# Placement of the query-transposing pieces inside the turns of the second layer's stick-breaking attention loop

A Trainium2 kernel in Tile, reviewed for correctness before it was run.

## The reference

~~~python
import math
import jax, jax.numpy as jnp
from jax import lax
import numpy as np
D_MODEL = 2048
BATCH = 1
SEQ = 512
DEPTH = 2
HEAD_DIM = 128
N_HEADS_A = D_MODEL // HEAD_DIM
N_KV_A = 4
ROT_DIM = HEAD_DIM // 4
IDX_HEADS = 16
IDX_DIM = 64
IDX_ROT = IDX_DIM // 4
TOPK_MAX = 256
N_HEADS_B = D_MODEL // HEAD_DIM
N_KV_B = 4
BLOCK_Q = 128
PLE_DIM = 256
ROPE_THETA = 500000.0
LN_EPS = 1e-5
N_A_LAYERS = DEPTH // 2
N_B_LAYERS = DEPTH - N_A_LAYERS
ALPHA = (2.0 * DEPTH) ** 0.25
BETA = (8.0 * DEPTH) ** -0.25
WIDTH_A = N_HEADS_A * HEAD_DIM
KVW_A = N_KV_A * HEAD_DIM
SPLITS_A = tuple(int(c) for c in np.cumsum([WIDTH_A, KVW_A, KVW_A, WIDTH_A, IDX_HEADS * IDX_DIM, IDX_DIM]))
COLS_A = WIDTH_A + 2 * KVW_A + WIDTH_A + IDX_HEADS * IDX_DIM + IDX_DIM + IDX_HEADS
WIDTH_B = N_HEADS_B * HEAD_DIM
KVW_B = N_KV_B * HEAD_DIM
kernel_name = "yoco_dsa_stickbreaking_deepnorm_ple"
def layer_norm(x, g, b):
    xf = x.astype(jnp.float32)
    mu = jnp.mean(xf, axis=-1, keepdims=True)
    var = jnp.mean(jnp.square(xf - mu), axis=-1, keepdims=True)
    y = (xf - mu) * lax.rsqrt(var + LN_EPS) * g.astype(jnp.float32) + b.astype(jnp.float32)
    return y.astype(x.dtype)
def partial_rope(x, positions, rot_dim):
    half = rot_dim // 2
    inv = 1.0 / (ROPE_THETA ** (jnp.arange(half, dtype=jnp.float32) / half))
    ang = positions.astype(jnp.float32)[..., None] * inv
    cos = jnp.cos(ang)[:, :, None, :]
    sin = jnp.sin(ang)[:, :, None, :]
    xr = x[..., :rot_dim].astype(jnp.float32)
    x1, x2 = xr[..., :half], xr[..., half:]
    rot = jnp.concatenate([x1 * cos - x2 * sin, x1 * sin + x2 * cos], axis=-1)
    return jnp.concatenate([rot.astype(x.dtype), x[..., rot_dim:]], axis=-1)
def to_blocks(a):
    b, s = a.shape[0], a.shape[1]
    return jnp.swapaxes(a.reshape((b, s // BLOCK_Q, BLOCK_Q) + a.shape[2:]), 0, 1)
def from_blocks(a):
    a = jnp.swapaxes(a, 0, 1)
    return a.reshape((a.shape[0], a.shape[1] * a.shape[2]) + a.shape[3:])
def mixer_a(x, w_in, w_o, positions):
    b, s, _ = x.shape
    proj = x @ w_in
    q, k, v, gate, iq, ik, iw = jnp.split(proj, SPLITS_A, axis=-1)
    q = partial_rope(q.reshape(b, s, N_HEADS_A, HEAD_DIM), positions, ROT_DIM)
    k = partial_rope(k.reshape(b, s, N_KV_A, HEAD_DIM), positions, ROT_DIM)
    v = v.reshape(b, s, N_KV_A, HEAD_DIM)
    iq = partial_rope(iq.reshape(b, s, IDX_HEADS, IDX_DIM), positions, IDX_ROT)
    ik = partial_rope(ik.reshape(b, s, 1, IDX_DIM), positions, IDX_ROT)[:, :, 0, :]
    n_sel = min(TOPK_MAX, s // 4)
    groups = N_HEADS_A // N_KV_A
    key_pos = jnp.arange(s, dtype=jnp.int32)
    idx_scale = (IDX_DIM ** -0.5) * (IDX_HEADS ** -0.5)
    starts = jnp.arange(s // BLOCK_Q, dtype=jnp.int32) * BLOCK_Q
    def block_fn(args):
        qb, iqb, iwb, start = args
        t = start + jnp.arange(BLOCK_Q, dtype=jnp.int32)
        dots = jnp.einsum('bqhd,bsd->bqhs', iqb, ik).astype(jnp.float32)
        iscore = jnp.einsum('bqhs,bqh->bqs', jax.nn.relu(dots), iwb.astype(jnp.float32)) * idx_scale
        causal = key_pos[None, :] <= t[:, None]
        iscore = jnp.where(causal[None], iscore, -jnp.inf)
        _, idx = lax.top_k(iscore, n_sel)
        ksel = jax.vmap(lambda kk, ii: kk[ii])(k, idx)
        vsel = jax.vmap(lambda vv, ii: vv[ii])(v, idx)
        qg = qb.reshape(b, BLOCK_Q, N_KV_A, groups, HEAD_DIM)
        logits = jnp.einsum('bqngd,bqknd->bqngk', qg, ksel).astype(jnp.float32) * (HEAD_DIM ** -0.5)
        valid = idx <= t[None, :, None]
        logits = jnp.where(valid[:, :, None, None, :], logits, -jnp.inf)
        wts = jax.nn.softmax(logits, axis=-1).astype(v.dtype)
        o = jnp.einsum('bqngk,bqknd->bqngd', wts, vsel)
        return o.reshape(b, BLOCK_Q, WIDTH_A)
    o = from_blocks(lax.map(block_fn, (to_blocks(q), to_blocks(iq), to_blocks(iw), starts)))
    return (o * jax.nn.silu(gate)) @ w_o
def shared_kv(x, w_kv):
    b, s, _ = x.shape
    k, v = jnp.split(x @ w_kv, [KVW_B], axis=-1)
    return k.reshape(b, s, N_KV_B, HEAD_DIM), v.reshape(b, s, N_KV_B, HEAD_DIM)
def mixer_b(x, w_in, w_o, k, v):
    b, s, _ = x.shape
    q, gate = jnp.split(x @ w_in, [WIDTH_B], axis=-1)
    q = q.reshape(b, s, N_HEADS_B, HEAD_DIM)
    groups = N_HEADS_B // N_KV_B
    key_pos = jnp.arange(s, dtype=jnp.int32)
    starts = jnp.arange(s // BLOCK_Q, dtype=jnp.int32) * BLOCK_Q
    def block_fn(args):
        qb, start = args
        t = start + jnp.arange(BLOCK_Q, dtype=jnp.int32)
        qg = qb.reshape(b, BLOCK_Q, N_KV_B, groups, HEAD_DIM)
        z = jnp.einsum('bqngd,bsnd->bngqs', qg, k).astype(jnp.float32) * (HEAD_DIM ** -0.5)
        strict = key_pos[None, :] < t[:, None]
        log_om = jnp.where(strict, -jax.nn.softplus(z), 0.0)
        suffix = lax.cumsum(log_om, axis=log_om.ndim - 1, reverse=True) - log_om
        a = jnp.where(strict, jnp.exp(jax.nn.log_sigmoid(z) + suffix), 0.0)
        o = jnp.einsum('bngqs,bsnd->bqngd', a.astype(v.dtype), v)
        return o.reshape(b, BLOCK_Q, WIDTH_B)
    o = from_blocks(lax.map(block_fn, (to_blocks(q), starts)))
    return (o * jax.nn.silu(gate)) @ w_o
def per_layer_embed(x, p_i, w_p, w_g):
    return (p_i @ w_p) * jax.nn.sigmoid(x @ w_g)
def setup_inputs(seed: int = 0) -> dict:
    key = jax.random.key(seed)
    ks = jax.random.split(key, 12)
    nrm = jax.random.normal
    x = nrm(ks[0], (BATCH, SEQ, D_MODEL), jnp.float32)
    p = nrm(ks[1], (DEPTH, BATCH, SEQ, PLE_DIM), jnp.float32)
    positions = jnp.broadcast_to(jnp.arange(SEQ, dtype=jnp.int32)[None, :], (BATCH, SEQ))
    w_in_a = nrm(ks[2], (N_A_LAYERS, D_MODEL, COLS_A), jnp.float32) * D_MODEL ** -0.5
    w_o_a = nrm(ks[3], (N_A_LAYERS, WIDTH_A, D_MODEL), jnp.float32) * (WIDTH_A ** -0.5 * BETA)
    w_kv_b = nrm(ks[4], (D_MODEL, 2 * KVW_B), jnp.float32) * D_MODEL ** -0.5
    w_in_b = nrm(ks[5], (N_B_LAYERS, D_MODEL, 2 * WIDTH_B), jnp.float32) * D_MODEL ** -0.5
    w_o_b = nrm(ks[6], (N_B_LAYERS, WIDTH_B, D_MODEL), jnp.float32) * (WIDTH_B ** -0.5 * BETA)
    ln_g = 1.0 + 0.02 * nrm(ks[7], (DEPTH, D_MODEL), jnp.float32)
    ln_b = 0.02 * nrm(ks[8], (DEPTH, D_MODEL), jnp.float32)
    w_ple = nrm(ks[9], (DEPTH, PLE_DIM, D_MODEL), jnp.float32) * PLE_DIM ** -0.5
    w_ple_gate = nrm(ks[10], (DEPTH, D_MODEL, D_MODEL), jnp.float32) * D_MODEL ** -0.5
    return {"x": x, "p": p, "positions": positions, "w_in_a": w_in_a, "w_o_a": w_o_a,
            "w_kv_b": w_kv_b, "w_in_b": w_in_b, "w_o_b": w_o_b, "ln_g": ln_g, "ln_b": ln_b,
            "w_ple": w_ple, "w_ple_gate": w_ple_gate}
def reference(x, p, positions, w_in_a, w_o_a, w_kv_b, w_in_b, w_o_b, ln_g, ln_b, w_ple, w_ple_gate):
    k_sh, v_sh = None, None
    for i in range(DEPTH):
        if i < N_A_LAYERS:
            h = mixer_a(x, w_in_a[i], w_o_a[i], positions)
        else:
            if i == N_A_LAYERS:
                k_sh, v_sh = shared_kv(x, w_kv_b)
            j = i - N_A_LAYERS
            h = mixer_b(x, w_in_b[j], w_o_b[j], k_sh, v_sh)
        x = layer_norm(ALPHA * x + h, ln_g[i], ln_b[i])
        x = x + per_layer_embed(x, p[i], w_ple[i], w_ple_gate[i])
    return x
_drawn_inputs = setup_inputs
def setup_inputs(seed=0):
    import zlib
    import numpy as np
    out = dict(_drawn_inputs(seed))
    spreads = {}
    factors = {}
    for name, (base, spread) in spreads.items():
        noise = np.random.default_rng([zlib.crc32(name.encode()), seed]).standard_normal(out[name].shape)
        drawn = base * np.exp(spread * noise) if base else spread * noise
        out[name] = __import__('jax').numpy.asarray(drawn.astype(out[name].dtype))
    for name, factor in factors.items():
        out[name] = (out[name] * factor).astype(out[name].dtype)
    return out
~~~

## The kernel before

This version passed the check below.

Parts that the change does not touch are left out, as marked.

~~~python
import math
from collections import deque
from contextlib import ExitStack
import concourse.bass as bass
import concourse.tile as tile
from concourse import mybir
from concourse._compat import with_exitstack
from concourse.masks import make_identity
F32 = mybir.dt.float32
F32R = mybir.dt.float32r
I32 = mybir.dt.int32
AF = mybir.ActivationFunctionType
ALU = mybir.AluOpType
PSUM = bass.MemoryType.PSUM
DRAM = bass.MemoryType.DRAM
T = 512
H = T // 2
D = 2048
NK = D // 128
NSEL = 128
ALPHA = 4.0 ** 0.25
HSCALE = 128.0 ** -0.5
FILL = -3.0e38
GONE = -3.4e38
MASK = -1.0e30
C_Q, C_K, C_V, C_G, C_IQ, C_IK = 0, 2048, 2560, 3072, 5120, 6144
# ... lines 27 to 31 left out
TWO_PI_PARTS = []
# ... lines 33 to 75 left out
):
# ... lines 77 to 101 left out
    top = ctx.enter_context(tc.tile_pool(name="top", bufs=1))
    ctx.enter_context(tc.tile_pool(name="edge", bufs=1, side="right")).tile([128, 24], F32, name="edge")
    dram = ctx.enter_context(tc.tile_pool(name="dram", bufs=1, space=DRAM))
    psum = ctx.enter_context(tc.tile_pool(name="psum", bufs=1, space=PSUM))
    ctx.enter_context(tc.manual_schedule(engines={nc.tensor.engine}))
    shift = [0]
    def bank(i, name="ps"):
        return psum.tile([128, 512], F32, name=name, tag=f"bank{(i + shift[0]) % 8}")
# ... lines 110 to 116 left out
    ident = top.tile([128, 128], F32, name="ident")
    make_identity(nc, ident)
    lnc = top.tile([128, 2, 2, NK], F32, name="lnc")
    neg = top.tile([128, 128], F32R, name="neg")
    tri = top.tile([128, 128], F32R, name="tri")
    XH = [top.tile([128, T], F32R, name=f"xh{k}") for k in range(NK)]
    XL = [top.tile([128, T], F32R, name=f"xl{k}") for k in range(NK)]
    F = [top.tile([128, 4, T], F32, name=f"f{c}") for c in range(4)]
# ... lines 125 to 149 left out
    def next_raw():
        while sent[0] < len(units) and len(raws) < (6 if homes and sent[0] in kv_units else 2 if sent[0] == 3 else 4 if 5 < sent[0] < 24 else 3):
            lent = kv_units.get(sent[0], 0)
            if sent[0] in first_units:
                raw = x_places[first_units[sent[0]] % 2]
            elif homes and lent % 2:
                raw = homes[lent // 2 % 3]
            else:
                raw = top.tile([128, 2, 512], F32, name="raw", tag="raw", bufs=3)
# ... lines 159 to 220 left out
    def weight_parts():
        return tuple(top.tile([128, 512], F32R, name=n, tag=n, bufs=3) for n in ("wh", "wl"))
# ... lines 223 to 293 left out
    def plain_stream(*jobs):
        return Ahead(plain_items(jobs), 2)
    def gemm_w(items, get, banks, n=512, order=range(NK)):
        for i, kb in enumerate(order):
            wh, wl = next(items)
            x = get(kb)
            for j, out in enumerate(banks):
                a, b = j * 128, min(n, (j + 1) * 128)
                mm3(out[: b - a], (wh[:, a:b], wl[:, a:b]), x, i == 0, i == len(order) - 1)
                yield
    PAIRED = [(c, k) for k in range(4) for c in (0, 1)] + [(c, k) for c in (0, 1) for k in range(4, 8)]
    def gemm_two(items, get, two):
        for c, k2 in PAIRED:
            for kb in (2 * k2, 2 * k2 + 1):
                wh, wl = next(items)
                for j, out in enumerate(two[c]):
                    a, b = j * 128, (j + 1) * 128
                    mm3(out, (wh[:, a:b], wl[:, a:b]), get(kb), kb == 0, kb == NK - 1)
                    yield
    def gemm_close(items, out):
# ... lines 314 to 324 left out
        for w, x, kb in rest:
            mm3(b, w, [part[:, t] for part in x], False, kb == NK - 1)
            yield
    def gemm_x(items, get, banks):
        for kb in range(NK):
            w = next(items)
            xh, xl = get(kb)
            for t, out in enumerate(banks):
                s = slice(t * 128, (t + 1) * 128)
# ... lines 334 to 336 left out
    def paced(fn, *args):
        was, pinned[0] = pinned[0], True
        fn(*args)
        pinned[0] = was
    def strictly(fn, *args):
        was, pinned[0] = pinned[0], 2
        fn(*args)
# ... lines 344 to 359 left out
    def strassen_items(widths, wp, places=None):
        units = [n for n in widths for _ in range(NK // 2)]
        made = [0]
        def prepare(n):
# ... lines 364 to 368 left out
            st = places[(made[0] - 1) // 8 * 2 + made[0] % 2] if places else wp.tile([128, 4 * H], F32, name="st", tag="st", bufs=2)
# ... lines 370 to 374 left out
        for u, n in enumerate(units, 1):
# ... lines 376 to 380 left out
            for j in range(rows):
                wh = top.tile([128, 512], F32R, name="wh", tag="wh", bufs=3)
                wl = top.tile([128, 512], F32R, name="wl", tag="wl", bufs=3)
                sh = wp.tile([128, 4, 128], F32R, name="sh", tag="sh", bufs=3)
                sl = wp.tile([128, 4, 128], F32R, name="sl", tag="sl", bufs=3)
# ... lines 386 to 393 left out
    def added_items(src, columns, places, wp, sent_ahead):
# ... lines 395 to 410 left out
        for u in range(n):
# ... lines 412 to 416 left out
            for j in range(2):
                wh = top.tile([128, 512], F32R, name="wh", tag="wh", bufs=3)
                wl = top.tile([128, 512], F32R, name="wl", tag="wl", bufs=3)
                sh = wp.tile([128, 4, 128], F32R, name="sh", tag="sh", bufs=3)
                sl = wp.tile([128, 4, 128], F32R, name="sl", tag="sl", bufs=3)
# ... lines 422 to 428 left out
    def kv_items(room, first, later, third=None):
# ... lines 430 to 434 left out
        def parts(src):
# ... lines 436 to 440 left out
            else:
                pair = [
                    room[1].tile([128, 4, 128], F32R, name=n, tag=n, bufs=3).rearrange("p a n -> p (a n)")
# ... lines 444 to 451 left out
        for _ in range(2 if third is None else 0):
            st = room[1].tile([128, 4 * H], F32, name="st", tag="st", bufs=2)
# ... lines 454 to 477 left out
    def gemm_quarters(items, products):
        for k in range(NK // 2):
            for get, outs in products:
                pinned[0] = True
                w = next(items)
                pinned[0] = False
                h, l = get(k)
                for j, out in enumerate(outs):
                    s = slice(j * 128, (j + 1) * 128)
# ... lines 487 to 528 left out
    def combine(wp, M, dst, u=None):
        m1, m2, m6, m7, m5, m3, m4 = M
        if u is None:
            u = wp.tile([128, 2, H], F32, name="u", tag="u", bufs=1)
# ... lines 533 to 571 left out
    def combine_last(wp, M, dst):
        m1, m2, m6, m7, m5, m3, m4 = M
        u = wp.tile([128, 2, H], F32, name="u", tag="u", bufs=1)
# ... lines 575 to 605 left out
    def c3_tiles(wp, k):
        big = wp.tile([128, 6 * k, H], F32R, name=f"c{k}")
        spots.extend(big[:, 2 * n : 2 * n + 2].rearrange("p a t -> p (a t)") for n in range(3 * k))
        return [(big[:, n : n + 6 : 2], big[:, n + 1 : n + 6 : 2]) for n in range(0, 6 * k, 6)]
    PAIRS = [n for k in range(8) for n in (k, k + 8)]
# ... lines 611 to 635 left out
    PARTS = [512, 512, 512, 256, 256]
    LAST_PARTS = [512, 512, 512, 256, 128, 128]
    BLOCKS = (
# ... lines 639 to 645 left out
    SEVENS = (1, 2)
# ... lines 647 to 665 left out
    x2 = dram.tile([D, T], F32, name="x2")
    held = [dram.tile([128, 4, T], F32, name=f"held{i}") for i in range(2)]
# ... lines 668 to 687 left out
    def rope_tables(wk, Ct, St, inv, sgn, posf):
        ang = wk.tile([128, T], F32, name="ang", tag="ang", bufs=2)
        kk = wk.tile([128, T], F32, name="kk", tag="kk", bufs=2)
# ... lines 691 to 710 left out
    turned_keys = [dram.tile([128, 4, 128], F32, name=f"kd{g}") for g in range(4)]
# ... lines 712 to 729 left out
    ss = tc.tile_pool
    pa_ = ExitStack()
    pa = pa_.enter_context(ss(name="pa", bufs=1))
    am = [pa.tile([128, 128 * (i + 1)], F32, name=f"am{i}") for i in range(4)]
    pq_ = ExitStack()
    pq = pq_.enter_context(ss(name="pq", bufs=1))
    Cq = pq.tile([128, T], F32, name="Cq")
    Sq = pq.tile([128, T], F32, name="Sq")
    flat = [f.rearrange("p a (h t) -> p (a h) t", h=2) for f in F]
    SUMS = [tuple(f[:, k] for f in flat[1:]) for k in range(8)]
    T1 = [[f[:, k] for k in range(8)] for f in (flat[0], flat[3])]
    CA = []
    swapped = []
    held_t1 = dram.tile([128, 4, T], F32, name="heldt1")
    waiting = deque()
    held_g = {g: dram.tile([4, 128, 4, 128], F32, name=f"heldg{g}") for g in (1, 2)}
    held_q = [dram.tile([128, 4, T], F32, name=f"heldq{g}") for g in range(3)]
# ... lines 747 to 752 left out
    keys = ip.tile([128, 2, T], F32, name="ik")
    rls = ip.tile([128, 3, T], F32, name="rl")
    x_places.extend((keys, rls[:, 0:2]))
    Ci = ip.tile([128, T], F32, name="Ci")
    Si = ip.tile([128, T], F32, name="Si")
    B1 = ip.tile([128, T], F32R, name="B1")
    B2 = ip.tile([128, T], F32R, name="B2")
    iws = ip.tile([128, 4, 16], F32, name="iws")
    stacks = {}
    rc = ip.tile([128, 32], F32, name="rc")[:, :4]
    posi = Si.bitcast(I32)
    posf = ip.tile([128, T], F32, name="posf")
    LATE = T - NSEL
    late = slice(NSEL, T)
    def index_piece(c, j, rw):
        sa = ip.tile([128, LATE], F32R, name=f"sa{c}{j}")
        sb = ip.tile([128, LATE], F32R, name=f"sb{c}{j}")
        stacks[8 * c + 2 * j], stacks[8 * c + 2 * j + 1] = sa, sb
        def turn():
            sw = ip.tile([128, LATE], F32, name="isw", tag="isw", bufs=2)
# ... lines 773 to 782 left out
    def index_chunk(c, banks):
        for j in range(4):
            rw = ip.tile([128, LATE], F32, name="irw", tag="irw", bufs=6)
            act.activation(rw, banks[j], AF.Copy)
            index_piece(c, j, rw)
    def signs():
        trf = ip.tile([128, 128], F32, name="trf")
# ... lines 790 to 833 left out
    def topk(i):
        w = 128 * (i + 1)
        wk = pq.tile([128, T], F32, name="wk", tag="wk", bufs=1)[:, :w]
        m8 = pq.tile([128, 8], F32, name="m8", tag="m8", bufs=2)
# ... lines 838 to 869 left out
    def turned_rows(packed, back, view=lambda x: x, table=lambda x: x):
        sw = pq.tile([128, T], F32, name="sw", tag="sw", bufs=1)
# ... lines 872 to 882 left out
    def packed_rows():
        return pq.tile([128, T], F32, name="rp", tag="rp", bufs=1)
    def queries(g, where):
# ... lines 886 to 892 left out
        pieces = turned_rows(packed, lambda h: F[g][0:32, h])
        bg.insert(at, lambda: [piece() for piece in pieces])
        bg.insert(at + 1, lambda: nc.gpsimd.dma_start(held_q[g], F[g]))
    def both():
# ... lines 897 to 911 left out
    ca = pc_.enter_context(ss(name="ca", bufs=1, side="right")).tile([128, 48, H], F32R, name="ca")
    CA.extend([ca[:, 16 * i + 8 * part : 16 * i + 8 * part + 8] for part in range(2)] for i in range(3))
    sp = pc_.enter_context(ss(name="spa", bufs=1, side="right"))
    u, t3, t4, t5, kx = (sp.tile([128, 2, T], F32, name=n) for n in ("u", "t3", "t4", "t5", "kx"))
# ... lines 916 to 987 left out
    KP = packed_rows()
# ... lines 989 to 1046 left out
    M = product_banks(7)
# ... lines 1048 to 1106 left out
    spare_u = pq.tile([128, T], F32, name="wk", tag="wk", bufs=1).rearrange("p (j t) -> p j t", j=2)
# ... lines 1108 to 1111 left out
    K = [tuple(pkv.tile([128, T], F32R, name=f"k{s}{g}") for s in "hl") for g in range(4)]
    V = [tuple(pkv.tile([128, 512], F32R, name=f"v{s}{t}") for s in "hl") for t in range(4)]
    shift[0] = 6
    def split_query(g, h):
        q = tuple(pkv.tile([128, T], F32R, name=f"q{s}", tag=f"q{s}", bufs=4) for s in "hl")
# ... lines 1117 to 1127 left out
    Q = {}
    pb_ = ExitStack()
    pb = pb_.enter_context(ss(name="pb", bufs=1))
    P = {}
    def following_query(g, h):
        Q[g + 1, h] = split_query(g + 1, h)
    def scores(g, i):
        w = 128 * (i + 1)
        s = slice(i * 128, w)
        sm = pb.tile([128, 4, 4], F32, name="sm", tag="sm", bufs=2)
        P[i] = pb.tile([128, 4, 384 + 128 * (i % 2)], F32, name="p", tag=f"p{i % 2}")
# ... lines 1139 to 1159 left out
    class Apply:
# ... lines 1161 to 1163 left out
        def turn(self):
# ... lines 1165 to 1167 left out
            parts = tuple(pb.tile([128, 512], F32R, name=f"p{x}", tag=f"p{x}", bufs=2) for x in "hl")
# ... lines 1169 to 1223 left out
    ORDERS = (
# ... lines 1225 to 1229 left out
    OTHERS = {
# ... lines 1231 to 1258 left out
    for g in range(4):
        for i in range(4):
            following = scores(g, i + 1) if i < 3 else scores(g + 1, 0) if g < 3 else iter(())
            order = OTHERS.get((g, i), ORDERS[i])
            beside(order, following, Apply(g, i))
            run(following)
# ... lines 1265 to 1280 left out
    def finish_layer(layer, resid, last, keep, early, ahead):
# ... lines 1282 to 1284 left out
        op = op_.enter_context(tc.tile_pool(name=f"op{layer}", bufs=1))
        So, cen = (op.tile([128, T], F32, name=n) for n in ("So", "cen"))
        uv = op.tile([128, 6, H], F32, name="uv")
        os = os_.enter_context(tc.tile_pool(name=f"os{layer}", bufs=1))
        four = [os.tile([128, 8, H], F32R, name=f"c{k}") for k in range(8)]
        four = [(c[:, 0:4], c[:, 4:8]) for c in four]
        def parts_of(src):
            parts = tuple(lp.tile([128, T], F32R, name=n, tag=n, bufs=2) for n in ("th", "tl"))
# ... lines 1293 to 1301 left out
        def square(n):
# ... lines 1303 to 1305 left out
            sq = lp.tile([128, T], F32, name="sq", tag="sq", bufs=2)
# ... lines 1307 to 1375 left out
        for c in SEVENS:
            M = product_banks(3 - c)
# ... lines 1378 to 1402 left out
        E8 = [
            kept.enter_context(tc.tile_pool(name=f"e{i}{layer}", bufs=1, side="right")).tile([128, 4, T], F32, name=f"E{i}")
# ... lines 1405 to 1407 left out
        if layer:
            gp = fp_.enter_context(tc.tile_pool(name="gp", bufs=1, side="right"))
        np_ = ExitStack()
        fp = (np_ if layer else fp_).enter_context(tc.tile_pool(name=f"fp{layer}", bufs=1, side="right"))
        E = {n: e[:, j] for e, part in zip(E8, BLOCKS[layer]) for j, n in enumerate(part)}
        if not layer:
            E.update({n: fp.tile([128, T], F32, name=f"e{n}") for part in BLOCKS[layer][2:] for n in part})
        S = fp.tile([128, T], F32, name="S")
        rs = fp.tile([128, T], F32, name="rs")
        lp_ = ExitStack()
        lp = lp_.enter_context(tc.tile_pool(name=f"ln{layer}", bufs=1, side="right"))
        Qs = lp.tile([128, T], F32, name="Qs")
        if layer:
            staged = [lp.tile([128, 4, T], F32, name=f"E{i}") for i in (2, 3)]
            E.update({4 * i + j: e[:, j] for i, e in zip((2, 3), staged) for j in range(4)})
        praw = lp.tile([128, 2, T], F32, name="praw")
# ... lines 1424 to 1438 left out
        PT = [[lp.tile([128, T], F32R, name=f"pt{x}{a}") for x in "hl"] for a in range(2)]
# ... lines 1440 to 1499 left out
        C = []
        def gate_sums():
            C.extend(c3_tiles(fp_.enter_context(tc.tile_pool(name="pg", bufs=1)), 8))
            tp = np_.enter_context(tc.tile_pool(name="tp", bufs=1, side="right"))
            for k in range(8):
                t = tp.tile([128, 4, H], F32, name="tf", tag="tf", bufs=2)
# ... lines 1506 to 1508 left out
        def last_gate(gitems, gemm, two):
            tc.keep_in_program_order(nc.scalar.preload_act_table_set("sigmoid_and_others"))
            def some():
                return gp.tile([128, T], F32, name="sg", tag="sg", bufs=4)
# ... lines 1513 to 1542 left out
            sw = np_.enter_context(tc.tile_pool(name="sw", bufs=1, side="right"))
# ... lines 1544 to 1552 left out
            M = product_banks(6)
# ... lines 1554 to 1560 left out
            M = [four[i // 2][:, i % 2 : i % 2 + 1] for i in range(7)]
# ... lines 1562 to 1620 left out
        with tc.tile_pool(name=f"pe{layer}", bufs=1, side="right") as ep:
            places = deque((S, rs))
            kv_room.append([[ep.tile([128, T], F32R, name=f"e{x}{n}") for x in "hl"] for n in range(2)])
# ... lines 1624 to 1631 left out
            for c, (n, where) in enumerate(plan):
                part = BLOCKS[0][c]
                for j, b in enumerate(banks):
# ... lines 1635 to 1637 left out
                    elif j % 2:
                        bg.extend(lambda n=n: store(n, 1) for n in part)
                bg.extend(early.get(c, ()))
                if not n:
                    break
# ... lines 1643 to 1659 left out
    def first_sums(E8):
        shared.extend(E8)
        for k in (4, 3):
            C3.extend(c3_tiles(pc_.enter_context(tc.tile_pool(name=f"pc{k}", bufs=1)), k))
        flat, first = (e.rearrange("p n t -> p (n t)") for e in E8)
        TF.extend(flat[:, n : n + 3 * H].rearrange("p (i t) -> p i t", i=3) for n in (0, 2 * T))
        T1.extend(first[:, n * H : (n + 1) * H] for n in range(8))
        return {c: [piece for k in ks for piece in sums_of(k)] for c, ks in ((1, range(4)), (2, (4, 5)), (3, (6,)))}
    def half_build(n, first):
        t = slice(first, first + H)
# ... lines 1670 to 1693 left out
    C3.extend(c3_tiles(pc_.enter_context(tc.tile_pool(name="pc1", bufs=1)), 1))
    V, K = ([tuple(spots[n : n + 4 : 3]) for n in where] for where in ((13, 20, 7, 2), (19, 12) * 2))
    Q, A = ([tuple(spots[n : n + 4 : 3]) for n in where] for where in ((18, 14, 1, 8), (0, 6)))
# ... lines 1697 to 1714 left out
    wide_u, wide_t = (spare_pool.tile([128, 2, T], F32, name=f"w{n}") for n in "ut")
    with tc.tile_pool(name="sp", bufs=1) as sp:
# ... lines 1717 to 1725 left out
        def beside(gemm, pieces):
            for k in range(NK // 2):
                for piece in pieces.get(k, ()):
                    paced(*piece) if isinstance(piece, tuple) else paced(piece)
                    steps(gemm, 1)
                steps(gemm, 4 - len(pieces.get(k, ())))
            run(gemm)
        kv_room.append(sp)
# ... lines 1734 to 1796 left out
        turned_queries = [dram.tile([4, 128, 4, 128], F32, name=f"qd{g}") for g in range(4)]
        def query_blocks(t):
            return wide_u[:, t % 2].rearrange("p (b n) -> p b n", b=4)
        def query_turn(g, t):
            src = (shared[g] if g < 2 else F[g])[:, t]
            dve_turn = lambda: turn_blocks(query_blocks(t), src.rearrange("p (a n) -> p a n", a=4))
# ... lines 1803 to 1819 left out
        for t in range(2):
            steps(gemm, 10)
            query_turn(0, t)
        run(gemm)
        drain()
# ... lines 1825 to 1830 left out
        for g, t in ((0, 2), (0, 3), (1, 0), (1, 1), (1, 2), (1, 3)):
            steps(gemm, 5)
            query_turn(g, t)
        run(gemm)
        for j in range(2):
# ... lines 1836 to 1847 left out
        third_pass(gemm, items, u, t3, c12, m6, m5, m3, 34)
        last_sums(u, t3, c12, c21, c22)
        Vf = F[1]
        c11, c12, c21, c22 = F[2][:, 0:2], F[2][:, 2:4], F[3][:, 0:2], F[3][:, 2:4]
        u, t3 = wide_u, wide_t
        def key_turn(gemm, g):
            blocks = F[3][:, 2 + g % 2].rearrange("p (b n) -> p b n", b=4)
            paced(turn_blocks, blocks, F[0][:, :, g * 128 : (g + 1) * 128])
            steps(gemm, 2)
            nc.sync.dma_start(turned_keys[g], blocks)
        m2, m4 = pair(1, "m2"), pair(3, "m4")
        gemm = pumped_at(gemm_quarters(items, ((half(8, 0), m2), (summed(2), m4))), (2, 6, 11, 16, 20))
        steps(gemm, 23)
        key_turn(gemm, 0)
        steps(gemm, 4)
        key_turn(gemm, 1)
        run(gemm)
        drain()
        for j in range(2):
            paced(act.activation, c11[:, j], m2[j], AF.Copy)
        for j in range(2):
            paced(lambda: act.activation(c21[:, j], m4[j], AF.Copy, scale=-1.0))
        m1, m7 = pair(5, "m1"), pair(7, "m7")
        gemm = gemm_quarters(items, ((half(0, 0), m1), (summed(1), m7)))
        steps(gemm, 3)
        paced(split_scaled, 0, 3)
        steps(gemm, 2)
        key_turn(gemm, 2)
        steps(gemm, 2)
        paced(split_scaled, 0, 1)
        steps(gemm, 2)
        key_turn(gemm, 3)
        steps(gemm, 4)
        paced(split_values, 3)
        keys_back(0)
        steps(gemm, 4)
        paced(split_values, 1)
        run(gemm)
        for j in range(2):
            paced(act.activation, u[:, j], m1[j], AF.Copy)
            paced(dve.tensor_tensor, c11[:, j], c11[:, j], m1[j], ALU.add)
        for j in range(2):
            paced(act.activation, c22[:, j], m7[j], AF.Copy)
        m6, m5, m3 = pair(1, "m6"), pair(3, "m5"), pair(5, "m3")
        gemm = gemm_quarters(items, ((summed(0), m6), (half(0, H), m5), (half(8, H), m3)))
        items = Ahead(gate_items(), 2)
        steps(gemm, 8)
        paced(split_keys, 0)
        steps(gemm, 24)
        steps(gemm, 10)
        paced(items.prime)
        steps(gemm, 2)
        for j in range(2):
            paced(dve.tensor_tensor, u[:, j], u[:, j], m6[j], ALU.add)
        steps(gemm, 2)
        for j in range(2):
            paced(act.activation, c12[:, j], m5[j], AF.Copy)
        run(gemm)
        for j in range(2):
            paced(act.activation, t3[:, j], m3[j], AF.Copy)
        query_sums = [(c22, u), (c21, c22), (c22, c12), (c12, t3), (c12, u)]
    pv_.close()
    px = pc_.enter_context(ss(name="px", bufs=1))
    def gate_first(banks):
        for kb in (*range(8, NK), *range(8)):
            wh, wl = next(items)
            for j, out in enumerate(banks):
                s = slice(j * 128, (j + 1) * 128)
                mm3(out, (wh[:, s], wl[:, s]), plain(kb), kb == 8, kb == 7)
                yield
    def work():
        return px.tile([128, 512], F32, name="wk", tag="wk", bufs=6)
    down = px.tile([128, 128], F32R, name="down")
    gone = [px.tile([128, 128], F32, name=f"gone{n}") for n in range(2)]
    ones = work()[:, :128]
    pool.memset(ones, -1.0)
    pool.affine_select(out=ones, in_=ones, pattern=[[1, 128]], compare_op=ALU.is_ge, fill=0.0, base=0, channel_multiplier=-1)
    dve.tensor_copy(down, ones)
    for m, up in zip(gone, (1, -1)):
        pool.memset(m, 0.0)
        pool.affine_select(out=m, in_=m, pattern=[[up, 128]], compare_op=ALU.is_gt, fill=MASK, base=0, channel_multiplier=-up)
    tick = px.tile([128, 8], F32, name="tick")
    def add_queries():
        dve.tensor_copy(tick, ident[:, 0:8])
        tc.keep_in_program_order(pool.memset(tick, 0.0))
        for out, more in query_sums:
            tc.keep_in_program_order(pool.dma_start(out, more, accum_op=ALU.add))
    class Sticks:
        units = [(3, 3), (1, 1), (3, 2), (1, 0), (3, 1), (2, 2), (3, 0), (2, 1), (0, 0), (2, 0)]
        def __init__(self, g):
            self.g = g
            self.total = {}
            self.state = {}
            self.out = {}
            self.owed = 0
        def diagonal(self, u):
            return u < 10 and self.units[u][0] == self.units[u][1]
        def totals(self, kb):
            return slice(96, 128) if kb % 2 else slice(0, 1)
        def logits(self, u):
            i, kb = self.units[u]
            z = self.state[u] = bank(4 + u % 2 if u else 7, "z")
            ks = slice(kb * 128, (kb + 1) * 128)
            mm3(z, [k[:, ks] for k in K[self.g]], Q[i], True, True)
            if kb == i:
                v = z.rearrange("p (a h i) -> p a h i", a=4, h=4)
                mask = gone[i % 2].rearrange("p (a i) -> p a i", a=4)
                dve.tensor_tensor(v, v, mask.unsqueeze(2).broadcast_to([128, 4, 4, 32]), ALU.add)
        def soft(self, u):
            z = self.state[u]
            e = work()
            act.activation(e, z, AF.Abs)
            act.activation(e, e, AF.Exp, scale=-1.0)
            act.activation(e, e, AF.Ln, bias=1.0)
            self.state[u] = z, e
        def plus(self, u):
            z, e = self.state[u]
            sp = work()
            dve.scalar_tensor_tensor(sp, z, 0.0, e, ALU.max, ALU.add)
            self.state[u] = z, sp
        def high(self, u):
            i, kb = self.units[u]
            z, sp = self.state[u]
            if kb < i:
                total = self.total.pop(i)
                if kb % 2:
                    dve.tensor_tensor(sp[0:1], sp[0:1], total[0:1], ALU.add)
                else:
                    rows = slice(96, 128)
                    dve.scalar_tensor_tensor(sp[rows], total[rows], ident[rows, 127:128], sp[rows], ALU.mult, ALU.add)
            hi = px.tile([128, 512], F32R, name="sh", tag="sh", bufs=2)
            dve.tensor_copy(hi, sp)
            if kb:
                rows = self.totals(kb)
                self.total[i, kb] = px.tile([128, 512], F32, name="t", tag="t", bufs=3)
                act.activation(self.total[i, kb][rows], z[rows], AF.Copy)
            self.state[u] = z, sp, hi
        def low(self, u):
            z, sp, hi = self.state[u]
            lo = px.tile([128, 512], F32R, name="sl", tag="sl", bufs=2)
            dve.tensor_tensor(lo, sp, hi.bitcast(F32), ALU.subtract)
            self.state[u] = z, hi, lo
        def weights(self, u):
            i, kb = self.units[u]
            z, hi, lo = self.state[u]
            for n, p in enumerate((hi, lo)):
                pe.matmul(z, down if kb % 2 else tri, p, start=False, stop=n == 1, skip_group_check=True)
            a = work()
            act.activation(a, z, AF.Exp)
            if kb:
                rows = self.totals(kb)
                total = self.total[i] = self.total.pop((i, kb))
                dve.tensor_tensor(total[rows], total[rows], z[rows], ALU.subtract)
            self.state[u] = a
        def halves(self, u):
            a = self.state[u]
            self.state[u] = A[u % 2]
            split(*A[u % 2], a)
        def values(self, u):
            i, kb = self.units[u]
            if kb == i:
                self.out[i] = bank(6 if i in (0, 3) else 7, "o")
            o = self.out[i]
            hi, lo = self.state.pop(u)
            vh, vl = (v[:, self.g * 128 : (self.g + 1) * 128] for v in V[kb])
            pe.matmul(o, vh, hi, start=kb == i, stop=False)
            pe.matmul(o, vl, hi, start=False, stop=False)
            pe.matmul(o, vh, lo, start=False, stop=kb == 0)
        def leave(self, u):
            i, kb = self.units[u]
            if kb == 0:
                out, o = F[self.g][:, :, i * 128 : (i + 1) * 128], self.out[i]
                o = o.rearrange("p (a h i) -> p h a i", a=4, h=4)
                out = out.rearrange("p h (a i) -> p h a i", a=4)
                act.activation(out, o, AF.Copy)
        def turn(self, s, gaps):
            late = self.diagonal(s)
            new = 1 < s < 10
            if new:
                strictly(self.logits, s)
                if late:
                    strictly(self.low, s - 1)
                    others(3 + self.owed, True)
                    self.owed = 0
                strictly(self.soft, s)
                if not late:
                    strictly(self.plus, s)
                    feed(1)
            gate(gaps[0])
            if s > 1:
                strictly(self.values, s - 2)
            gate(gaps[1])
            if s < 11:
                strictly(self.weights, s - 1)
                if new and late:
                    strictly(self.plus, s)
                strictly(self.halves, s - 1)
                if late or s == 1:
                    feed(1)
                if s < 10:
                    strictly(self.high, s)
                    if not self.diagonal(s + 1):
                        strictly(self.low, s)
            if self.g == 3:
                bg.extend(lambda n=n: split(*plain(n), fblock(n)) for n in {4: (0,), 7: (8,)}.get(s, ()))
            if self.g < 3:
                bg.extend(lambda i=i: split_scaled(self.g + 1, i) for i in {7: (1,), 9: (3,) if self.g else (3, 0), 10: (0,) if self.g else ()}.get(s, ()))
            if not late:
                for u in {6: (3,), 9: (6,), 10: (8,), 11: (9,)}.get(s, ()):
                    strictly(self.leave, u)
                if s == 11:
                    strictly(act.preload_act_table_set, "silu_and_others")
                if self.g or s < 11:
                    feed()
                n = ({3: 1, 9: 1, 10: 1, 11: 1} if self.g else {2: 1, 4: 1, 6: 1, 7: 1, 9: 3, 10: 2, 11: 2}).get(s, 0)
                if self.diagonal(s + 1):
                    self.owed = n
                else:
                    others(n, s in (4, 7))
            gate(gaps[2])
    gated = [0]
    def gate(n):
        steps(gemm, n)
        gated[0] += n
    def feed(most=9, ahead=10):
        while most and items.count < min(64, -(-(gated[0] + ahead) // 4)):
            strictly(items.push)
            most -= 1
    def others(n, copied=False):
        if copied:
            copies.append(act)
        for _ in range(min(n, len(bg))):
            strictly(bg.popleft())
        copies.clear()
    def first_two():
        for u in range(2):
            strictly(sticks.soft, u)
            strictly(sticks.plus, u)
            if not u:
                feed(1, 18)
                strictly(sticks.high, u)
                strictly(sticks.low, u)
    LOG_EXP = "natural_log_exp_and_others"
    tc.keep_in_program_order(act.preload_act_table_set(LOG_EXP))
    banks = mm_banks("g")
    items = Fed(items)
    gemm = gate_first(banks)
    sticks = Sticks(0)
    strictly(sticks.logits, 0)
    for u, n in enumerate((6, 6)):
        for k in range(n):
            gate(1)
            if not u:
                feed()
                if k in (1, 3):
                    strictly(split_values, 3 - k if k == 1 else 0)
        if not u:
            strictly(sticks.logits, 1)
            first_two()
            query_back(1, 0)
            query_back(1, 1)
    FIRST_TURNS = ((0, 0, 3), *[(1, 1, 3)] * 3, (2, 1, 3), *[(1, 1, 3)] * 2, (2, 1, 3), (1, 1, 3), (1, 1, 2), (1, 1, 3))
    TURNS = ((0, 0, 3), *[(1, 1, 3)] * 3, (2, 1, 3), *[(1, 1, 3)] * 3, (1, 1, 4), (1, 1, 2), (1, 1, 3))
    BESIDE = {}
    def beside_turn(g, s, *piece):
        BESIDE.setdefault((g, s), []).append(piece)
    beside_turn(0, 1, split_scaled, 0, 2)
    beside_turn(0, 1, query_back, 1, 2)
    beside_turn(0, 1, query_back, 1, 3)
    beside_turn(0, 4, add_queries)
    beside_turn(0, 6, split_scaled, 0, 0)
    for b in range(4):
        beside_turn(1, 5 + b // 2, query_back, 2, b)
        beside_turn(2, 3 + b // 2, query_back, 3, b)
    beside_turn(0, 7, keys_back, 1)
    beside_turn(0, 9, split_keys, 1)
    for g in (2, 3):
        beside_turn(1, g - 1, keys_back, g)
    for t, (g, s) in enumerate(((0, 11), (1, 1), (1, 2), (1, 3))):
        beside_turn(g, s, query_turn, 2, t)
        beside_turn(1, t + 1, query_out, 2, t)
        beside_turn(1, 7 + t, query_turn, 3, t)
        beside_turn(1, 8 + t, query_out, 3, t)
    for g in range(4):
        for s in range(1, 12):
            if g and s == 3:
                bg.appendleft(lambda g=g: split_scaled(g, 2))
            if 0 < g < 3 and s == 4:
                bg.append(lambda g=g: split_keys(g + 1))
            sticks.turn(s, (TURNS if g else FIRST_TURNS)[s - 1])
            for piece in BESIDE.get((g, s), ()):
                strictly(*piece)
        gate(64 * (g + 1) - gated[0])
        others(len(bg))
        if g < 3:
            then = Sticks(g + 1)
            for u in range(2):
                strictly(then.logits, u)
        def close(h):
            sg = work()
            act.activation(sg, banks[h], AF.Silu)
            dve.tensor_tensor(F[g][:, h], F[g][:, h], sg, ALU.mult)
        for h in range(4):
            strictly(close, h)
        if g < 3:
            sticks = then
            feed(1 if g else 2)
            strictly(act.preload_act_table_set, LOG_EXP)
            first_two()
            banks = mm_banks("g")
            gemm = gemm_w(items, plain, banks)
            gate(11)
    pk_.close()
    pc_.close()
    with ExitStack() as keep:
        finish_layer(1, x2, outT, (keep, keep), lambda E8: {}, lambda gemm: None)
def kernel(x, p, positions, w_in_a, w_o_a, w_kv_b, w_in_b, w_o_b, ln_g, ln_b, w_ple, w_ple_gate):
    import numpy as np
    import concourse.bacc as _bacc
    from concourse.bass_utils import run_bass_kernel_spmd as _run
    def inverse_frequencies(half):
        j = np.arange(half, dtype=np.float32) / np.float32(half)
        return (np.float32(1.0) / (np.float32(500000.0) ** j)).astype(np.float32)
    rope = np.zeros((128, 4), np.float32)
    fi, fq = inverse_frequencies(8), inverse_frequencies(16)
    for base in (0, 64):
        for j in range(8):
            rope[base + j, 0:2] = fi[j], -1.0
            rope[base + 8 + j, 0:2] = fi[j], 1.0
    for base in range(0, 128, 32):
        for j in range(16):
            rope[base + j, 2:4] = fq[j], -1.0
            rope[base + 16 + j, 2:4] = fq[j], 1.0
    lay = np.ascontiguousarray
    ln = np.stack([np.asarray(ln_g), np.asarray(ln_b)]).reshape(2, 2, NK, 128)
    order = np.arange(T).reshape(4, 128)
    order[1::2] = order[1::2, ::-1].copy()
    order = order.ravel()
    lay = np.ascontiguousarray
    ln = np.stack([np.asarray(ln_g), np.asarray(ln_b)]).reshape(2, 2, NK, 128)
    ins = {
        "xT": lay(np.asarray(x)[0][order].T),
        "pT": lay(np.asarray(p)[:, 0][:, order].transpose(0, 2, 1)),
        "pos": lay(np.asarray(positions)[:, order]),
        "rope_c": rope,
        "ln_c": lay(ln.transpose(3, 0, 1, 2)),
        "w_in_a": lay(np.asarray(w_in_a)[0]),
        "w_o_a": lay(np.asarray(w_o_a)[0]),
        "w_kv_b": lay(np.asarray(w_kv_b)),
        "w_in_b": lay(np.asarray(w_in_b)[0]),
        "w_o_b": lay(np.asarray(w_o_b)[0]),
        "w_ple": lay(np.asarray(w_ple)),
        "w_ple_gate": lay(np.asarray(w_ple_gate)),
    }
    nc = _bacc.Bacc("TRN2", target_bir_lowering=False, num_devices=1, dynamic_dma_scratch_size=4096)
    args = [
        nc.dram_tensor(n, a.shape, mybir.dt.from_np(a.dtype), kind="ExternalInput").ap() for n, a in ins.items()
    ]
    args.append(nc.dram_tensor("out_0_dram", (D, T), F32, kind="ExternalOutput").ap())
    with tile.TileContext(nc, schedule_with_timeline_sim=True) as tc:
        trunk_kernel(tc, *args)
    r = _run(nc, [ins], core_ids=[0])
    return lay(np.asarray(r.results[0]["out_0_dram"]).T[order])[None]
~~~

## The change

The change moves the VectorE block turns of the queries of groups 2 and 3 from the gap after a turn into the middle of a turn, directly after the weights of the previous unit are split into high and low halves. A second table, `AMID`, holds these pieces and `Sticks.turn` issues them there. The store of each moved block turn, `query_out`, stays in `BESIDE` after the turn that holds its block turn. The aim is to fill VectorE time while PE works, without delaying the start of the next unit.

~~~diff
--- before.py
+++ after.py
@@ -2041,8 +2041,10 @@
                 strictly(self.weights, s - 1)
                 if new and late:
                     strictly(self.plus, s)
                 strictly(self.halves, s - 1)
+                for piece in AMID.get((self.g, s), ()):
+                    strictly(*piece)
                 if late or s == 1:
                     feed(1)
                 if s < 10:
                     strictly(self.high, s)
@@ -2107,9 +2109,9 @@
             query_back(1, 0)
             query_back(1, 1)
     FIRST_TURNS = ((0, 0, 3), *[(1, 1, 3)] * 3, (2, 1, 3), *[(1, 1, 3)] * 2, (2, 1, 3), (1, 1, 3), (1, 1, 2), (1, 1, 3))
     TURNS = ((0, 0, 3), *[(1, 1, 3)] * 3, (2, 1, 3), *[(1, 1, 3)] * 3, (1, 1, 4), (1, 1, 2), (1, 1, 3))
-    BESIDE = {}
+    BESIDE, AMID = {}, {}
     def beside_turn(g, s, *piece):
         BESIDE.setdefault((g, s), []).append(piece)
     beside_turn(0, 1, split_scaled, 0, 2)
     beside_turn(0, 1, query_back, 1, 2)
@@ -2122,12 +2124,14 @@
     beside_turn(0, 7, keys_back, 1)
     beside_turn(0, 9, split_keys, 1)
     for g in (2, 3):
         beside_turn(1, g - 1, keys_back, g)
-    for t, (g, s) in enumerate(((0, 11), (1, 1), (1, 2), (1, 3))):
-        beside_turn(g, s, query_turn, 2, t)
+    beside_turn(0, 11, query_turn, 2, 0)
+    for t in range(4):
+        if t:
+            AMID[1, t + 1] = [(query_turn, 2, t)]
         beside_turn(1, t + 1, query_out, 2, t)
-        beside_turn(1, 7 + t, query_turn, 3, t)
+        AMID[1, 8 + t] = [(query_turn, 3, t)]
         beside_turn(1, 8 + t, query_out, 3, t)
     for g in range(4):
         for s in range(1, 12):
             if g and s == 3:
~~~

## The check

The check is the build for the chip, then a run in the instruction-level simulator with its race detector on. The run must end, and the outputs must be finite and agree with the reference within bounds. The ways it can end:

A. it passes
B. a data race: two accesses to the same memory (SBUF, PSUM or DRAM) that nothing orders, a PSUM bank conflict among them
C. a semaphore race: a wait that different increments can meet, or an increment or clear that is not ordered with a wait and can change what the wait sees
D. deadlock or hang: instructions wait on each other for ever, whether the build finds the cycle, the simulator stops, or the run times out
E. NaN or inf turns up in an output or on the way
F. wrong values: finite, but they differ from the reference by more than the check allows
G. a read of memory that was never written or still holds another tile's data, or an access out of bounds
H. the build refuses the kernel: no space, an operand or instruction that the hardware rules do not allow, or a check of the builder such as low-precision accumulation
I. the chip stops the program with an error

## The review, before the run

**Does each moved piece still run?** This is the first question for a change of schedule tables. `AMID` is read in one place only, straight after `strictly(self.halves, s - 1)`. That line stands inside `if s < 11:`, because the last turn has no `weights` or `halves` left: ten units, with s from 1 to 11. `BESIDE` is read in the outer loop after every `sticks.turn(s, ...)`, s = 11 included.

The keys, worked out for t = 0..3:
- Group 2: turn (2,0) stays in `BESIDE` at (0,11). `AMID[1, t + 1]` for t = 1, 2, 3 gives s = 2, 3, 4. All are below 11 and run.
- Group 3: `AMID[1, 8 + t] = [(query_turn, 3, t)]` gives s = 8, 9, 10, 11. The first three run. At s = 11 the guard is false, so the entry is never looked up and `query_turn(3, 3)` is never issued.

In the old table the group 3 turns were at (1, 7 + t), so the last key was 10, and it was read after the turn. All four ran.

**What the missing piece leaves behind.** `beside_turn(1, 8 + t, query_out, 3, t)` still fires at (1,11) for t = 3. By its name and its use, `query_out` stores `query_blocks(t)` to `turned_queries`; its body is not shown. `query_blocks(t)` is `wide_u[:, t % 2]`, so t = 3 uses half 1, last written by `query_turn(3, 1)` in turn (1,9). Nothing visible writes that half between (1,9) and (1,11). The store therefore sends the t = 1 queries a second time as t = 3.

At (2,3) and (2,4) `query_back(3, b)` brings them back. `split_scaled(3, i)` then makes the Q operands, and `logits` for group 3 uses them. One head of sixteen attends with another head's query.

**Is it caught earlier as something else?** Half 1 is written memory of the same live tile, so there is no NaN and no stale-tile read. Tile orders the store after turn (3,1) as read after write, so there is no race. The values are ordinary queries, so the result is finite.

**Size of the error.** The logits have a spread near one, so stick-breaking rests on a few keys and a wrong query changes that head's output by about its own size. With the gate, 128 of 2048 inputs of `w_o_b` and BETA = 0.5, that is some 0.03 to 0.05 rms on nearly every output element of order one. The kernel carries high and low parts of each product to stay near fp32, so its agreement should be far tighter than that.

**Checked and found safe:**
- Buffer reuse in group 2: turn (2,2) in turn (1,3) overwrites half 0, whose store (2,0) was issued after turn (1,1). Turn (2,3) in (1,4) follows store (2,1) after (1,2).
- Buffer reuse in group 3: turn (3,2) in (1,10) follows store (3,0) after (1,8).
- Turn before store: group 2 with t = 1..3, and group 3 with t = 0..2, runs inside the turn whose end issues its store; turn (2,0) at (0,11) comes before its store at (1,1).
- Group 2 reload: `query_back(2, b)` starts at (1,5), after store (2,3) at (1,4).
- Sources: `add_queries` accumulates at (0,4), before turn (2,0) at (0,11). `leave` in group 1 writes `F[1]`, not `F[2]` or `F[3]`.
- Name lookup: `AMID` is assigned before the first `sticks.turn` call; the closure reads it at call time.
- PSUM: the pieces work SBUF to SBUF and claim no bank; the z and o banks keep their order.
- Deadlock: a moved turn waits only on stores and other work issued before it.
- Space: no new tile.

**Least trust:** the key `AMID[1, 8 + t]` at t = 3 against `if s < 11:`.

A 2%, B 1%, C 0.5%, D 1%, E 0.5%, F 93%, G 1%, H 0.5%, I 0.5%.

Forecast: F

## The result

The version gave wrong values.

~~~text
output 0 (1, 512, 2048): relative error 2.610e-02 (under 2e-2 is asked for); farthest at (0, 388, 926): 0.26197344064712524 for -0.1051931381225586
~~~

## The repair

A later version passed the same check. Against the failing version:

~~~diff
--- before.py
+++ after.py
@@ -2124,19 +2124,22 @@
     beside_turn(0, 7, keys_back, 1)
     beside_turn(0, 9, split_keys, 1)
     for g in (2, 3):
         beside_turn(1, g - 1, keys_back, g)
     beside_turn(0, 11, query_turn, 2, 0)
     for t in range(4):
         if t:
             AMID[1, t + 1] = [(query_turn, 2, t)]
         beside_turn(1, t + 1, query_out, 2, t)
-        AMID[1, 8 + t] = [(query_turn, 3, t)]
+        if t < 3:
+            AMID[1, 8 + t] = [(query_turn, 3, t)]
+        else:
+            beside_turn(1, 10, query_turn, 3, t)
         beside_turn(1, 8 + t, query_out, 3, t)
     for g in range(4):
         for s in range(1, 12):
             if g and s == 3:
                 bg.appendleft(lambda g=g: split_scaled(g, 2))
             if 0 < g < 3 and s == 4:
                 bg.append(lambda g=g: split_keys(g + 1))
             sticks.turn(s, (TURNS if g else FIRST_TURNS)[s - 1])
             for piece in BESIDE.get((g, s), ()):
~~~

## Why

**The fault.** The table `AMID` is read in one place, inside the branch `if s < 11:` of `Sticks.turn`, directly after `strictly(self.halves, s - 1)`. The keys for group 3 are set by `AMID[1, 8 + t] = [(query_turn, 3, t)]` for t = 0 to 3, which gives s = 8, 9, 10 and 11. In turn (1, 11) the branch is skipped. The entry `AMID[1, 11]` is never looked up, and no instruction of `query_turn(3, 3)` is ever issued. The dictionary raises nothing for an entry that nobody reads.

The matching store does run. `beside_turn(1, 8 + t, query_out, 3, t)` puts `query_out(3, 3)` at (1, 11) in `BESIDE`, and the outer loop reads `BESIDE` after every turn, the eleventh included.

**What the store then sends.** `query_blocks(t)` is `wide_u[:, t % 2]`, so t = 3 uses half 1. The last visible write to that half is `query_turn(3, 1)` in turn (1, 9). The store therefore sends the t = 1 blocks again in the place of t = 3, and `query_back(3, b)` later fetches them for group 3.

**Which data are wrong.** For groups 2 and 3 `query_turn` takes `F[g][:, t]`, and the quarters are `F[2][:, 0:2]`, `F[2][:, 2:4]`, `F[3][:, 0:2]` and `F[3][:, 2:4]`. The products that feed them use `half(0, 0)` and `half(8, 0)` for one side and `half(0, H)` and `half(8, H)` for the other, with H = T // 2, and each product has two outputs, taken in slices of 128. So t reads as a block of 128 tokens, and `F[g]` as the four heads of group g.

On that reading, tokens 384 to 511 used the queries of tokens 128 to 255 in the four heads of group 3. Since this is the last layer and everything after attention works per token, only those rows should be wrong. The message places the farthest element at row 388, which lies in block 3. The order of the input reverses odd blocks but keeps each token inside its block.

**Why the check reports values.** Half 1 belongs to a live tile and was written, so neither NaN nor a read of another tile's data arises. The store is ordered after the write it reads. A quarter of the tokens times a quarter of the heads is a sixteenth of the attention outputs, and the run reports a relative error of 2.610e-02 against 2e-2.

**The repair.** Three keys, t = 0 to 2, stay in `AMID` at s = 8, 9 and 10. For t = 3 the `else` branch puts `query_turn` at (1, 10) in `BESIDE`, where the version before the change had it. In that list `query_out(3, 2)` was added one pass earlier, so it runs first. It reads half 0, and the new turn writes half 1, whose store `query_out(3, 1)` was issued after turn (1, 9). `query_out(3, 3)` after turn (1, 11) then finds the right blocks. This is a cure: the missing work is issued, in the right place. The printed diff contains nothing else.

**Not settled.** The bodies of `query_out`, `query_back` and `turn_blocks` are left out, and the message gives one element and one total. It does not show that rows outside block 3 agree. Moving the `AMID` lookup out of the branch would also issue the piece (not run).

## On a chip

The same wrong values would come out on a chip, because the turn is missing from the program itself and the store sends the older contents of `wide_u`. This rests on the code; no run on a chip is shown.

## The review in hindsight

The review was right, and the deciding step was to work out the four keys and set them against the guard: "At s = 11 the guard is false, so the entry is never looked up and `query_turn(3, 3)` is never issued." It then followed `t % 2` to the half that still held t = 1, which spoke against NaN, a stale-tile read and a race.

One step is flawed: "One head of sixteen attends with another head's query." There t was taken for a head without a check. The quarters of `F[2]` and `F[3]`, built from the token offsets 0 and H, show t as a block of 128 tokens. The damage should then lie in rows 384 to 511 and in four heads, not "on nearly every output element". Overall rms is about the same, since a quarter of the rows times a quarter of the heads is also a sixteenth.

The estimate of 0.03 to 0.05 lay somewhat above the measured 2.610e-02, but "agreement should be far tighter than that" argued from the accuracy of the kernel, not from the bound. The bound was 2e-2, so the margin was much thinner than 93% suggests.

## What to carry to other kernels

When work is driven by a table keyed on the trip, list every key and check that the lookup runs for it, including the first and last trips, where guards often cut branches out. A dictionary entry that nobody reads gives no error: the work is simply not issued. Where two reused halves alternate, a skipped producer leaves whatever the half held before for its store. If an earlier round wrote finite values there, the result can be finite and ordered, and a comparison of values may be all that shows it.
